# A change to a kernel

A Trainium2 kernel in raw Bass. Each change is traced through the code before it is run; then its result is given, and at the end why.

## The inputs

From the reference program:

~~~python
D_MODEL = 1024
BATCH = 1
SEQ = 256
DEPTH = 1
DEC_BATCH = 8
DEC_SEQ = 1
PAST_LEN = 2048
PAGE_SIZE = 128
GLA_HEADS = 4
GLA_KEY_WIDTH = D_MODEL // 2
GLA_VAL_WIDTH = D_MODEL
GLA_DK = GLA_KEY_WIDTH // GLA_HEADS
GLA_DV = GLA_VAL_WIDTH // GLA_HEADS
GLA_GATE_RANK = 16
GLA_GATE_TAU = 16.0
GLA_CHUNK = 64
RG_WIDTH = D_MODEL
RG_BLOCKS = 8
RG_BLOCK_W = RG_WIDTH // RG_BLOCKS
CONV_W = 4
RG_C = 8.0
N_BRANCH = 2
N_IN = 2 * GLA_KEY_WIDTH + 2 * GLA_VAL_WIDTH + GLA_GATE_RANK + RG_WIDTH + N_BRANCH * D_MODEL
N_EXPERTS = 32
TOP_K = 4
D_EXPERT = D_MODEL
SWIGLU_LIMIT = 7.0
SWIGLU_ALPHA = 1.702
MOE_BLOCK = 128
DEEPNORM_ALPHA = (2.0 * DEPTH) ** 0.25
DEEPNORM_BETA = (8.0 * DEPTH) ** -0.25
LN_EPS = 1e-5
kernel_name = 'gla_rglru_moe_deepnorm_step'
~~~

The reference program's inputs, by name, type and shape:

~~~text
x_prompt: float32 [1, 256, 1024]
x_sample: float32 [8, 1, 1024]
state_gla: float32 [1, 8, 4, 128, 256]
state_rglru: float32 [1, 8, 1024]
state_conv: float32 [1, 8, 3, 1024]
ln1_g: float32 [1, 1024]
ln1_b: float32 [1, 1024]
w_in: float32 [1, 1024, 6160]
gla_w_a2: float32 [1, 16, 512]
gla_b_a: float32 [1, 512]
gla_norm_g: float32 [1, 1024]
rg_conv_w: float32 [1, 4, 1024]
rg_conv_b: float32 [1, 1024]
rg_w_a: float32 [1, 8, 128, 128]
rg_b_a: float32 [1, 1024]
rg_w_x: float32 [1, 8, 128, 128]
rg_b_x: float32 [1, 1024]
rg_lambda: float32 [1, 1024]
b_merge: float32 [1, 2048]
w_branch: float32 [1, 2, 1024, 1024]
w_o: float32 [1, 1024, 1024]
ln2_g: float32 [1, 1024]
ln2_b: float32 [1, 1024]
router_w: float32 [1, 1024, 32]
router_b: float32 [1, 32]
moe_w_gu: float32 [1, 32, 1024, 2048]
moe_b_gu: float32 [1, 32, 2048]
moe_w_down: float32 [1, 32, 1024, 1024]
moe_b_down: float32 [1, 32, 1024]
~~~

## The kernel

This version passes the check below. Parts that the changes do not touch are left out, as marked.

~~~python
from contextlib import ExitStack
import concourse.bass as bass
from concourse import mybir
F32 = mybir.dt.float32
BF16 = mybir.dt.bfloat16
F32R = mybir.dt.float32r
I32 = mybir.dt.int32
ALU = mybir.AluOpType
ACT = mybir.ActivationFunctionType
AX_X = mybir.AxisListType.X
P = 128
D = 1024
NB = D // P
SEQ, DEC = 256, 8
T = SEQ + DEC
H, DK, DV = 4, 128, 256
CH = 64
NCH = SEQ // CH
RANK = 16
CW = 4
CIN = CW - 1 + SEQ + DEC * CW
COUT = CIN - (CW - 1)
E = 32
SPLITS = 3
CAP = 64
PAIRS = E // 2
PASSES = -(-T // CAP)
F = D
ALPHA = 2.0 ** 0.25
EPS = 1e-5
LIMIT, SWISH = 7.0, 1.702
TILES = [(0, P), (P, P), (2 * P, DEC)]
NT = len(TILES)
FAR = 4096.0
WCOL = 256
SLOT = NB * T
PACK = {}
# ... lines 38 to 43 left out
NPACK = _at
OUT_CONVP, OUT_CONVS, OUT_HP, OUT_HS = 0, 24, 24 + 192, 24 + 192 + 8
NOUT = OUT_HS + NB * DEC
def mixer_jobs():
    jobs = [f"xr{n}" for n in range(NB)] + ["low"]
    jobs += [f"k{n}" for n in range(H)]
    for n in range(NB):
        jobs += [f"r{n}", f"i{n}"]
    jobs += [f"q{n}" for n in range(H)] + [f"v{n}" for n in range(NB)]
    jobs += [f"z{n}" for n in range(H)] + [f"g{n}" for n in range(NB)]
    jobs += [f"vt{t}{s}" for t in range(NT) for s in range(2)] + [f"kt{t}" for t in range(NT)] + ["sc"]
    jobs += [f"m{n}" for n in range(2 * NB)] + [f"b1{n}" for n in range(NB)]
    jobs += ["od0", "od1"] + [f"ot{n}" for n in range(NB)] + [f"b0{n}" for n in range(NB)]
    jobs += [f"wo{n}" for n in range(6)] + [f"yt{t}0" for t in range(NT)]
    jobs += [f"wo{n}" for n in range(6, NB)] + [f"yt{t}1" for t in range(NT)]
    jobs += [f"xt{n}" for n in range(4)] + [f"xt{n}" for n in range(4, NB)] + ["lg", "rk"]
    return jobs
def build(nc, xT, w_in, w_branch, w_o, gla_w_a2, rg_w_a, rg_w_x, state_gla, pack, b_gu, ln1_g, ln1_b, ln2_g, ln2_b,
          router_b, w_gu, w_down, b_down, y_prompt, y_sample, gla_prompt, gla_sample, small):
    jobs = mixer_jobs()
# ... lines 64 to 68 left out
    tiles = []
    def add_tiles(name, matrix, col, blocks):
        for b in range(0, blocks, 2):
            tiles.append((name, b, matrix, col + b * P))
# ... lines 73 to 79 left out
    add_tiles("b0", w_branch[0, 0], 0, NB)
# ... lines 81 to 83 left out
    NSPLIT = len(split_jobs)
    split_of = {n: p for p, n in enumerate(split_jobs)}
    with ExitStack() as ctx:
        def sb(name, shape, dt=F32):
            return ctx.enter_context(nc.sbuf_tensor(name, shape, dt))
        def ps(name, shape):
            return ctx.enter_context(nc.psum_tensor(name, shape, F32))
        def sem(name):
            return ctx.enter_context(nc.semaphore(name))
# ... lines 93 to 97 left out
        dstate = [gu_w[:, 5 + i // 2, (i % 2) * D:(i % 2 + 1) * D] for i in range(4)]
        x_in = sb("x_in", [P, NB, T])
        WB = NB * P
# ... lines 101 to 107 left out
        def slot(i, first=0, size=SLOT):
            return arena[:, i * SLOT + first:i * SLOT + first + size]
        def blocks(ap, n):
            return ap.rearrange("p (n t) -> p n t", n=n)
        HALF = H * T
# ... lines 113 to 122 left out
        qT = blocks(slot(8, HALF, HALF), H)
# ... lines 124 to 136 left out
        otok = slot(8, 0, NT * D).rearrange("p (t n) -> p t n", t=NT)
# ... lines 138 to 149 left out
        HF = F // 2
# ... lines 151 to 161 left out
        b3 = slot(1, 1024, F).bitcast(BF16)[0:3 * E, :]
        braw = gu_w[0:3 * E, 4, :]
        y2 = slot(0, 0, NT * D).rearrange("p (t n) -> p t n", t=NT)
        consts = sb("consts", [P, NPACK])
        def con(name):
            a, w = PACK[name]
            return consts[:, a:a + w]
# ... lines 169 to 171 left out
        before = sb("before", [P, P])
        ones = sb("ones", [P, P])
        causal = sb("causal", [P, CH])
        keep = sb("keep", [P, T])
# ... lines 176 to 179 left out
        rb = sb("rb", [P, E])
        Sg = sb("Sg", [P, H, DV])
        km = slot(9, 1088, 2 * H * DK)[0:DEC, :].rearrange("p (a n) -> p a n", a=2)
        rest = [ytok[:, 0, :], ytok[:, 1, :], Sg[:, :, :].rearrange("p h v -> p (h v)")]
        ebl = sb("ebl", [P, H, NCH])
        ebd = sb("ebd", [P, H, DEC])
        qd = sb("qd", [P, H, DEC])
        odT = sb("odT", [P, NB, DEC])
        sp_ = sb("sp_", [P, 5, NB])
        st = sb("st", [P, NT, H, 6])
        mv = sb("mv", [P, NT, H, 2])
        rs = sb("rs", [P, 2, NT * H])
        st1 = sb("st1", [P, NT, 2, 6])
        mv1 = sb("mv1", [P, NT, 2])
# ... lines 194 to 208 left out
        NRX = (PASSES + 1) * E
# ... lines 210 to 218 left out
        ob = ps("ob", [P, 2, 512])
        GATE, UP, DOWN, ACTT = (pool4[:, i, :] for i in range(4))
        GATH, SCAT, SCAT2 = ub, ob, ub
        last_bank = [ub[:, 0, :], ub[:, 1, :], ob[:, 1, :], pool4[:, 2, :], pool4[:, 3, :], ob[:, 0, :]]
        tile_in = [sem(f"tile_in{i}") for i in range(4)]
        filled = [sem(f"filled{i}") for i in range(4)]
        drained = [sem(f"drained{i}") for i in range(4)]
        x_hi, x_lo, w_hi, w_lo_first, w_lo = (sem(n) for n in ("x_hi", "x_lo", "w_hi", "w_lo_first", "w_lo"))
        x_again = sem("x_again")
        x_landed, pack_in, low_in, a2_in, gate_in = (sem(n) for n in ("x_landed", "pack_in", "low_in", "a2_in", "gate_in"))
        ln_in, ln2_in, rb_in, bdn_in = (sem(n) for n in ("ln_in", "ln2_in", "rb_in", "bdn_in"))
        dst_in = [sem(f"dst_in{i}") for i in range(4)]
        dst_out = [sem(f"dst_out{i}") for i in range(4)]
        stored = sem("stored")
        stored_early = sem("stored_early")
        pool_c = sem("pool_c")
# ... lines 235 to 240 left out
        km_done, d_full, d_done, od_full, od_sb = (sem(n) for n in ("km_done", "d_full", "d_done", "od_full", "od_sb"))
# ... lines 242 to 248 left out
        braw_in, b3_step, oh_ready = sem("braw_in"), sem("b3_step"), sem("oh_ready")
# ... lines 250 to 261 left out
        def bank(name):
            return pool4[:, job[name] % 4, :]
        def open_job(eng, name):
            i = job[name]
            if i >= 4:
                eng.wait_ge(drained[i % 4], i // 4)
        def wait_filled(eng, name):
            eng.wait_ge(filled[job[name] % 4], job[name] // 4 + 1)
        def wait_drained(eng, name):
            eng.wait_ge(drained[job[name] % 4], job[name] // 4 + 1)
        fl = lambda name: filled[job[name] % 4]
        dr = lambda name: drained[job[name] % 4]
        def raw_block(p):
            i, half = tile_of[split_jobs[p]]
            return ring[:, i % 4, :, half * P:(half + 1) * P]
        def wait_raw(eng, p):
            i = tile_of[split_jobs[p]][0]
            eng.wait_ge(tile_in[i % 4], 16 * (i // 4 + 1))
        class Steps:
            def __init__(self, eng, s):
                self.eng, self.s, self.n, self.base = eng, s, 0, 0
            def done(self, ins):
                ins.then_inc(self.s, 1)
                self.n += 1
            def settle(self):
                self.eng.wait_ge(self.s, self.base + self.n)
        def moe_loops(eng, body):
            with eng.Fori(0, PAIRS) as pair:
                body(pair, pair)
            eng.wait_ge(flag_done, 1)
            over = eng.value_load(flag[0:1, 0:1], min_val=0, max_val=1)
            with eng.If(over == 1):
                with eng.Fori(1, PASSES) as turn:
                    with eng.Fori(0, PAIRS) as pair:
                        body(turn * PAIRS + pair, pair)
        block = ctx.enter_context(nc.Block())
        @block.sync
        def _(sp):
            sp.dma_start(x_raw, xT).then_inc(x_landed, 16)
            for i, (name, b, matrix, col) in enumerate(tiles):
                if i >= 4:
                    former = tiles[i - 4]
                    wait_filled(sp, f"{former[0]}{former[1] + 1}")
                sp.dma_start(ring[:, i % 4, :, :],
                             matrix[:, col:col + WCOL].rearrange("(k p) n -> p k n", p=P)).then_inc(tile_in[i % 4], 16)
                if i == 0:
                    sp.dma_start(consts[:, :], pack).then_inc(pack_in, 16)
                    sp.dma_start(low_w[:, :, :], w_in[0, :, low0:low0 + RANK].rearrange("(k p) n -> p k n", p=P)
                                 ).then_inc(low_in, 16)
                    sp.dma_start(a2[:, :], gla_w_a2[0]).then_inc(a2_in, 16)
                if name == "b1" and b == NB - 2:
                    wait_filled(sp, f"m{2 * NB - 1}")
                    sp.dma_start(x_in[:, :, :], xT).then_inc(x_again, 16)
                if i == 2:
                    for part in range(3):
                        sp.dma_start(braw[part * E:(part + 1) * E, :], b_gu[0]).then_inc(braw_in, 16)
                if i == 1:
                    sp.dma_start(gate_w[:, 0, :, :], rg_w_a[0].rearrange("n c d -> c n d")).then_inc(gate_in, 16)
                    sp.dma_start(gate_w[:, 1, :, :], rg_w_x[0].rearrange("n c d -> c n d")).then_inc(gate_in, 16)
            sp.wait_ge(b3_step, 5)
            for i in range(4):
                sp.wait_ge(dst_out[i], 32)
            def body(it, pair):
                for j in range(2):
                    n = it * 2 + j
                    for k in range(NB):
                        sp.wait_ge(gu_used, n * NB + k + 1)
                        sp.dma_start(gu_w[:, k, :], w_gu[0, bass.ds(pair * 2 + j, 1), k * P:(k + 1) * P, :]
                                     .rearrange("e p n -> (e p) n")).then_inc(gu_in[k], 16)
                    for k in range(NB):
                        sp.wait_ge(dn_used, n * NB + k + 1)
                        sp.dma_start(dn_w[:, k, :], w_down[0, bass.ds(pair * 2 + j, 1), k * P:(k + 1) * P, :]
                                     .rearrange("e p n -> (e p) n")).then_inc(dn_in[k], 16)
            moe_loops(sp, body)
            for t, (first, rows) in enumerate(TILES):
                sp.wait_ge(y2_done, t + 1)
                dst = y_prompt[0, first:first + rows, :] if t < 2 else y_sample.rearrange("b s d -> (b s) d")
                sp.dma_start(dst, y2[0:rows, t, :]).then_inc(stored, 16)
            sp.wait_ge(stored, 16 * NT)
        @block.gpsimd
        def _(pool):
            g = nc.gpsimd
            g.memset(ident[:, :], 0.0).then_inc(pool_c, 1)
            g.memset(ones[:, :], 1.0).then_inc(pool_c, 1)
            g.memset(keep[:, :], 1.0).then_inc(pool_c, 1)
            g.iota(iota[:, :], pattern=[[1, CAP]], base=0, channel_multiplier=0,
                   allow_small_or_imprecise_dtypes=True).then_inc(pool_c, 1)
            pool.wait_ge(pool_c, 4)
            g.affine_select(out=ident[:, :], in_=ident[:, :], compare_op=ALU.not_equal, fill=1.0, base=0,
                            pattern=[[-1, P]], channel_multiplier=1).then_inc(pool_c, 1)
            g.affine_select(out=before[:, :], in_=ones[:, :], compare_op=ALU.is_gt, fill=0.0, base=0,
                            pattern=[[1, P]], channel_multiplier=-1).then_inc(pool_c, 1)
            for c in range(2):
                pool.wait_ge(pool_c, 6 + c)
                g.affine_select(out=causal[c * CH:(c + 1) * CH, :], in_=ones[c * CH:(c + 1) * CH, 0:CH],
                                compare_op=ALU.is_ge, fill=0.0, base=0, pattern=[[1, CH]],
                                channel_multiplier=-1).then_inc(pool_c, 1)
            pool.wait_ge(pool_c, 8)
            g.memset(keep[:, 0:SEQ:CH], 0.0).then_inc(pool_c, 1)
            g.memset(keep[:, SEQ:T], 0.0).then_inc(pool_c, 1)
            for part in range(3):
                pool.wait_ge(pool_c, 10 + part)
                g.iota(which[part * E:(part + 1) * E, :], pattern=[[0, CAP]], base=0, channel_multiplier=1,
                       allow_small_or_imprecise_dtypes=True).then_inc(pool_c, 1)
            pool.wait_ge(pool_c, 13)
            g.iota(eid[:, 0:E], pattern=[[1, E]], base=0, channel_multiplier=0,
                   allow_small_or_imprecise_dtypes=True).then_inc(pool_c, 1)
            pool.wait_ge(pool_c, 14)
            g.memset(eid[:, E:E + 1], 0.0).then_inc(pool_c, 1)
            def low_part(p):
                pool.wait_ge(w_hi, p + 1)
                if p > 2:
                    pool.wait_ge(w_lo, p - 2)
                g.tensor_tensor(wl[p % SPLITS][:, :, :], raw_block(p), wh[p % SPLITS][:, :, :], ALU.subtract
                                ).then_inc(w_lo, 1)
            BIASED = 15
            for p in range(2, BIASED):
                low_part(p)
            pool.wait_ge(w_lo, BIASED - 2)
            pool.wait_ge(braw_in, 48)
            def bias_part(part):
                r = slice(0, (3 - part) * E)
                if part:
                    g.tensor_tensor(braw[r, :], braw[r, :], b3[r, :], ALU.subtract).then_inc(b3_step, 1)
                    pool.wait_ge(b3_step, 2 * part)
                g.tensor_copy(b3[r, :], braw[r, :]).then_inc(b3_step, 1)
                pool.wait_ge(b3_step, 2 * part + 1)
            pool.wait_ge(pool_c, 15)
            bias_part(0)
            for p in range(BIASED, NSPLIT - NB - 4):
                low_part(p)
                if p == NSPLIT - 2 * NB + 2:
                    pool.wait_ge(w_lo, p - 1)
                    bias_part(1)
                    bias_part(2)
            for b in range(DEC):
                i = b % 4
                if b >= 4:
                    pool.wait_ge(d_done, b - 3)
                    pool.wait_ge(od_full, b - 3)
                    pool.dma_start(gla_sample[0, b - 4].rearrange("h p v -> p h v"),
                                   dstate[i].rearrange("p (h v) -> p h v", h=H)).then_inc(dst_out[i], 16)
                    low_part(NSPLIT - NB + b)
                    pool.wait_ge(dst_out[i], 16)
                pool.dma_start(dstate[i].rearrange("p (h v) -> p h v", h=H),
                               state_gla[0, b].rearrange("h p v -> p h v")).then_inc(dst_in[i], 16)
                if b == 3:
                    pool.dma_start(rb[:, :], router_b.partition_broadcast(P).rearrange("p a e -> p (a e)")).then_inc(rb_in, 16)
                    for p in range(NSPLIT - NB - 4, NSPLIT - NB + 4):
                        low_part(p)
            for b in range(4, DEC):
                pool.wait_ge(d_done, b + 1)
                pool.wait_ge(od_full, b + 1)
                pool.dma_start(gla_sample[0, b].rearrange("h p v -> p h v"),
                               dstate[b % 4].rearrange("p (h v) -> p h v", h=H)).then_inc(dst_out[b % 4], 16)
            pool.wait_ge(s_done, NCH * H)
            pool.dma_start(gla_prompt[0, 0].rearrange("h p v -> p h v"), Sg[:, :, :]).then_inc(stored_early, 16)
# ... lines 419 to 421 left out
            wait_filled(pool, "b16")
            pool.dma_start(ln1[:, 0, :], ln1_g.partition_broadcast(P).rearrange("p a e -> p (a e)")).then_inc(ln_in, 16)
            pool.dma_start(ln1[:, 1, :], ln1_b.partition_broadcast(P).rearrange("p a e -> p (a e)")).then_inc(ln_in, 16)
            wait_drained(pool, "b07")
            pool.dma_start(ln2[:, 0, :], ln2_g.partition_broadcast(P).rearrange("p a e -> p (a e)")).then_inc(ln2_in, 16)
            pool.dma_start(ln2[:, 1, :], ln2_b.partition_broadcast(P).rearrange("p a e -> p (a e)")).then_inc(ln2_in, 16)
            wait_drained(pool, "wo7")
            g.memset(eo, 0.0).then_inc(eo_zero, 1)
# ... lines 430 to 439 left out
            for i, t in enumerate((2, 0, 1)):
                rows = TILES[t][1]
                y = rest[t][0:rows, :]
                if t == 2:
                    pool.wait_ge(xp_hi, 2)
                    g.tensor_tensor(y, x1[0:rows, t, :], xparts[t][0][0:rows, :], ALU.subtract).then_inc(xp_r1_small, 1)
                else:
                    pool.wait_ge(xp_r2, i)
# ... lines 448 to 452 left out
        def _(pe):
            mm = nc.tensor.matmul
            def project(name, rhs):
                i, half = tile_of[name]
                pe.wait_ge(tile_in[i % 4], 16 * (i // 4 + 1))
                open_job(pe, name)
                for k in range(NB):
                    last = mm(bank(name)[:, 0:T], ring[:, i % 4, k, half * P:(half + 1) * P], rhs[:, k, :],
                              start=(k == 0), stop=(k == NB - 1))
                last.then_inc(fl(name), 1)
            def project_x(name):
                p = split_of[name]
                pe.wait_ge(w_hi, p + 1)
                pe.wait_ge(*((w_lo_first, p + 1) if p < 2 else (w_lo, p - 1)))
                open_job(pe, name)
                h, l = wh[p % SPLITS], wl[p % SPLITS]
                for k in range(NB):
                    if p == 0:
                        pe.wait_ge(x_lo, k + 1)
                    for w, x in ((h, xh[:, k, :]), (h, xl[k]), (l, xh[:, k, :])):
                        last = mm(bank(name)[:, 0:T], w[:, k, :], x, start=(k == 0 and w is h and x is not xl[k]),
                                  stop=(k == NB - 1 and w is l))
                last.then_inc(fl(name), 1)
            def turn(name, pieces):
                open_job(pe, name)
                for out, in_ in pieces:
                    rows = in_.shape[0]
                    last = nc.tensor.transpose(out, in_, ident[0:rows, 0:rows])
                last.then_inc(fl(name), 1)
# ... lines 482 to 557 left out
            for b in range(DEC):
                pe.wait_ge(km_done, b + 1)
                pe.wait_ge(s_done, NCH * H)
                if b:
                    pe.wait_ge(d_done, b)
                for h in range(H):
                    last = mm(ub[:, h // 2, (h % 2) * DV:(h % 2 + 1) * DV], km[:, b % 2, h * DK:(h + 1) * DK],
                              vtok[0:DEC, 2, h * DV:(h + 1) * DV], start=True, stop=True)
                last.then_inc(d_full, 1)
                project_x(f"m{NB + b}")
                pe.wait_ge(d_done, b + 1)
                for n in range(NB):
                    h, col = n // 2, (n % 2) * P
                    last = mm(ob[:, 0, n * DEC + b:n * DEC + b + 1],
                              dstate[b % 4][:, h * DV + col:h * DV + col + P], qd[:, h, b:b + 1],
                              start=(b == 0 and n == 0), stop=True, skip_group_check=True)
                last.then_inc(od_full, 1)
            pe.wait_ge(od_full, DEC)
            pe.sem_inc(gu_used, NB)
            pe.wait_ge(rg_done, 2)
            for n in range(NB):
                project(f"b1{n}", hs)
            pe.wait_ge(od_sb, 1)
            for s in range(2):
                name = f"od{s}"
                turn(name, [(bank(name)[0:DEC, c * P:(c + 1) * P], odT[:, 4 * s + c, :]) for c in range(4)])
            pe.wait_ge(o_norm, NT)
            for n in range(NB):
                name = f"ot{n}"
                turn(name, [(bank(name)[:, first:first + rows], otok[0:rows, t, n * P:(n + 1) * P])
                            for t, (first, rows) in enumerate(TILES)])
            for n in range(NB):
                wait_drained(pe, f"ot{n}")
            for n in range(NB):
                project(f"b0{n}", oT)
            for n in range(NB):
                wait_drained(pe, f"b0{n}")
            for s in range(2):
                for n in (range(6), range(6, NB))[s]:
# ... lines 597 to 607 left out
            def logits(k):
                wait_drained(pe, f"xt{k}")
                return mm(ob[0:E, 0, 0:T], router_w[:, k, :], x1T[:, k, :], start=(k == 0), stop=(k == NB - 1))
# ... lines 611 to 631 left out
            def gather():
                for n in range(NB):
                    for t in range(NT):
                        for part in range(3):
                            last = mm(GATH[:, n // 4, n % 4 * P:(n % 4 + 1) * P], xparts[t][part][:, n * P:(n + 1) * P],
                                      pick[:, t, :], start=(t == 0 and part == 0), stop=(t == NT - 1 and part == 2))
                last.then_inc(gath_done, 1)
            def turn_weights(done):
                for t, (first, rows) in enumerate(TILES):
                    last = nc.tensor.transpose(SCAT[:, 0, first:first + rows], wpick[0:rows, t, :],
                                               ident[0:rows, 0:rows])
                last.then_inc(done, 1)
# ... lines 644 to 648 left out
            def body(it, pair):
                for j in range(2):
                    n = it * 2 + j
                    if j == 0:
                        pe.wait_ge(xg_ready, it + 1)
                    pe.wait_ge(gu_read, n + 1)
                    pe.wait_ge(oh_ready, n + 1)
                    quarters = [((GATE, UP)[f // 2][f % 2 * CAP:(f % 2 + 1) * CAP, :], slice(f * HF, (f + 1) * HF))
                                for f in range(4)]
                    for out, cols in quarters:
                        mm(out, oh[:, :], b3[:, cols], start=True, stop=False)
                    for k in range(NB):
                        pe.wait_ge(gu_in[k], n * 16 + 16)
                        for out, cols in quarters:
                            last = mm(out, xg[:, k, j * CAP:(j + 1) * CAP], gu_w[:, k, cols],
                                      start=False, stop=(k == NB - 1))
                        last.then_inc(gu_used, 1)
                    if j == 0:
                        pe.wait_ge(wpicked, it + 1)
                        pe.wait_ge(scat_read, it * 5 + 1)
                        turn_weights(scat_done)
                        pe.wait_ge(eo_ready, n + 1)
                        for d in range(4):
                            pe.wait_ge(scat_read, it * 5 + 2 + max(d - 1, 0))
                            for x in range(2):
                                last = mm((SCAT, SCAT2)[d % 2][:, x, 0:T], eo[:, (2 * d + x) * P:(2 * d + x + 1) * P],
                                          swT, start=True, stop=True)
                            last.then_inc(scat_done, 1)
                    else:
                        pe.wait_ge(picked, it + 2)
                        pe.wait_ge(scat_read, it * 5 + 6)
                        gather()
                    pe.wait_ge(act_ready, n + 1)
                    for c in range(4):
                        last = nc.tensor.transpose(ACTT[:, c * P:(c + 1) * P], act_s[:, c * P:(c + 1) * P], ident[:, :])
                    last.then_inc(act_tr, 1)
                    pe.wait_ge(actt_ready, n + 1)
                    pe.wait_ge(eo_ready, n + 1)
                    for k in range(NB):
                        pe.wait_ge(dn_in[k], n * 16 + 16)
                        for s in range(2):
                            last = mm(DOWN[s * CAP:(s + 1) * CAP, :], act_t[:, k % 4, k // 4 * CAP:(k // 4 + 1) * CAP],
                                      dn_w[:, k, s * HF:(s + 1) * HF], start=(k == 0), stop=(k == NB - 1))
                        last.then_inc(dn_used, 1)
# ... lines 693 to 712 left out
        def _(sc):
            me = Steps(sc, act)
            a = nc.scalar.activation
            def high_part(p):
                if p >= NSPLIT:
                    return
                if p >= SPLITS:
                    wait_filled(sc, split_jobs[p - SPLITS])
                wait_raw(sc, p)
                nc.scalar.copy(wh[p % SPLITS][:, :, :], raw_block(p)).then_inc(w_hi, 1)
            def after(name):
                high_part(split_of[name] + SPLITS)
# ... lines 725 to 782 left out
            sc.wait_ge(b_done, 2)
            a(zb[:, :, 0:SEQ], zb[:, :, 0:SEQ], ACT.Exp, scale=-1.0 / 16).then_inc(b_exp, 1)
            for n in range(NB):
                wait_filled(sc, f"g{n}")
                a(gT[:, n, :], bank(f"g{n}")[:, 0:T], ACT.Sigmoid).then_inc(gsig, 1)
                after(f"g{n}")
            for t, (first, rows) in enumerate(TILES):
                for s in range(2):
                    name = f"vt{t}{s}"
                    wait_filled(sc, name)
                    nc.scalar.copy(vtok[0:rows, t, s * 512:(s + 1) * 512], bank(name)[0:rows, :]).then_inc(dr(name), 1)
            def merge_gate(n):
                wait_filled(sc, f"m{n}")
                dst = mgla[:, n, :] if n < NB else mrg[:, n - NB, :]
                a(dst, bank(f"m{n}")[:, 0:T], ACT.Sigmoid, bias=con("b_merge")[:, n:n + 1]).then_inc(dr(f"m{n}"), 1)
                after(f"m{n}")
            sc.wait_ge(gla_in, 5)
            for name in ("kt0", "kt1", "kt2"):
                wait_filled(sc, name)
            for c in range(NCH):
                if c % 2 == 1:
                    sc.wait_ge(o_full, c + 1)
                    nc.scalar.copy(otok[:, c // 2, :], ob[:, :, :].rearrange("p a n -> p (a n)")).then_inc(o_read, 1)
                merge_gate(2 * c)
                merge_gate(2 * c + 1)
            for b in range(DEC):
                merge_gate(NB + b)
            sc.wait_ge(od_full, DEC)
            nc.scalar.copy(odT[:, :, :].rearrange("p n b -> p (n b)"), ob[:, 0, 0:NB * DEC]).then_inc(od_sb, 1)
            sc.wait_ge(o_var, 1)
            a(rs[:, 0, 0:2 * H], rs[:, 0, 0:2 * H], ACT.Sqrt).then_inc(o_std, 1)
            for s in range(2):
                wait_filled(sc, f"od{s}")
                nc.scalar.copy(otok[0:DEC, 2, s * 512:(s + 1) * 512], bank(f"od{s}")[0:DEC, :]).then_inc(dr(f"od{s}"), 1)
            sc.wait_ge(o_var, 2)
            a(rs[0:DEC, 0, 2 * H:3 * H], rs[0:DEC, 0, 2 * H:3 * H], ACT.Sqrt).then_inc(o_std, 1)
            for n in range(NB):
                wait_filled(sc, f"ot{n}")
            for s in range(2):
                for t, (first, rows) in enumerate(TILES):
                    name = f"yt{t}{s}"
                    wait_filled(sc, name)
                    nc.scalar.copy(ytok[0:rows, t, s * 512:(s + 1) * 512], bank(name)[0:rows, :]).then_inc(dr(name), 1)
            sc.wait_ge(y_var, 1)
            a(rs1[:, 0, :], rs1[:, 0, :], ACT.Sqrt).then_inc(y_std, 1)
            def x1_hi(t):
                rows = TILES[t][1]
                if t == 2:
                    sc.wait_ge(x1_small, 2)
                    sc.wait_ge(xp_zero, 3)
                else:
                    sc.wait_ge(x1_done, t + 1)
                nc.scalar.copy(xparts[t][0][0:rows, :], x1[0:rows, t, :]).then_inc(xp_hi, 1)
            def x1_mid(t):
                rows = TILES[t][1]
                if t == 2:
                    sc.wait_ge(xp_r1_small, 1)
                else:
                    sc.wait_ge(xp_r1, t + 1)
                nc.scalar.copy(xparts[t][1][0:rows, :], rest[t][0:rows, :]).then_inc(xp_mid, 1)
            for n in range(NB):
                wait_filled(sc, f"xt{n}")
                a(x1T[:, n, :], bank(f"xt{n}")[:, 0:T], ACT.Identity, bias=con("ln1_b")[:, n:n + 1],
                  scale=con("ln1_g")[:, n:n + 1]).then_inc(dr(f"xt{n}"), 1)
                if n in (4, 5, 6):
                    x1_hi({4: 0, 5: 2, 6: 1}[n])
# ... lines 849 to 863 left out
            def body(it, pair):
                for j in range(2):
                    n = it * 2 + j
                    sc.wait_ge(gclip, n + 1)
                    a(sbuf_, gbuf, ACT.Sigmoid, scale=SWISH).then_inc(sig_done, 1)
                    sc.wait_ge(act_tr, n + 1)
                    nc.scalar.copy(act_t, ACTT.rearrange("p (c s) -> p c s", c=4)).then_inc(actt_ready, 1)
                    if j == 1:
                        sc.wait_ge(gath_done, it + 2)
                        nc.scalar.copy(xg, GATH[:, :, :].rearrange("p a n -> p (a n)").rearrange("p (n c) -> p n c", n=NB)
                                       ).then_inc(xg_ready, 1)
                    sc.wait_ge(dn_used, n * NB + 2 * NB)
                    sc.wait_ge(scat_done, it * 5 + 5)
                    for s in range(2):
                        last = nc.scalar.copy(eo[j * CAP:(j + 1) * CAP, s * HF:(s + 1) * HF],
                                              DOWN[s * CAP:(s + 1) * CAP, :])
                    last.then_inc(eo_ready, 1)
# ... lines 881 to 886 left out
        def _(v):
            me = Steps(v, dve)
            V = nc.vector
# ... lines 890 to 952 left out
            V.tensor_copy(outs[:, OUT_HP:OUT_HS].rearrange("p (n f) -> p n f", f=1), hs[:, :, SEQ - 1:SEQ]
                          ).then_inc(small_done, 1)
            V.tensor_copy(blocks(outs[:, OUT_HS:NOUT], NB), hs[:, :, SEQ:T]).then_inc(small_done, 1)
            v.wait_ge(small_done, 4)
            V.memset(mx[:, :, :], 0.0).then_inc(rg_done, 1)
            V.memset(lg[:, :, :], 0.0).then_inc(rg_done, 1)
            for h in range(H):
                v.wait_ge(z_abs, h + 1)
                ts(za[:, h, :], bank(f"z{h}")[:, 0:T], con("b_a")[:, h:h + 1], 0.0, ALU.add, ALU.min
                   ).then_inc(dr(f"z{h}"), 1)
            for h in range(H):
                wait_drained(v, f"z{h}")
            v.wait_ge(z_ln, 2)
            me.done(tt(za, za, zb, ALU.subtract))
            me.settle()
            v.wait_ge(pool_c, 10)
            for h in range(H):
                me.done(V.tensor_tensor_scan(bc[:, h, :], keep[:, :], za[:, h, :], 0.0, ALU.mult, ALU.add))
# ... lines 971 to 974 left out
            tt(zb[:, :, 0:SEQ].rearrange("p h (c t) -> p h c t", c=NCH), bcc,
               ebl[:, :, :].unsqueeze(3).to_broadcast([P, H, NCH, CH]), ALU.subtract).then_inc(b_done, 1)
            v.wait_ge(b_exp, 2)
            tt(qe, qT, eb, ALU.mult).then_inc(gla_in, 1)
            tt(ke, kT, enb, ALU.mult).then_inc(gla_in, 1)
            v.wait_ge(b_exp, 3)
            tt(kd[:, :, 0:SEQ], kT[:, :, 0:SEQ], zb[:, :, 0:SEQ], ALU.mult).then_inc(gla_in, 1)
            V.tensor_copy(kd[:, :, SEQ:T], kT[:, :, SEQ:T]).then_inc(gla_in, 1)
            v.wait_ge(b_done, 2)
            me.done(V.tensor_copy(ebl[:, :, :], eb[:, :, CH - 1:SEQ:CH]))
            me.done(V.tensor_copy(qd[:, :, :], qT[:, :, SEQ:T]))
            V.tensor_copy(ebd[:, :, :], eb[:, :, SEQ:T]).then_inc(gla_in, 1)
            for n in range(NB):
                v.wait_ge(gsig, n + 1)
                stt(gT[:, n, :], bank(f"g{n}")[:, 0:T], con("norm_g")[:, n:n + 1], gT[:, n, :], ALU.mult, ALU.mult
                    ).then_inc(dr(f"g{n}"), 1)
            for t, (first, rows) in enumerate(TILES):
                name = f"kt{t}"
                wait_filled(v, name)
                V.tensor_copy(kdt[0:rows, t, :], bank(name)[0:rows, :]).then_inc(dr(name), 1)
            wait_filled(v, "sc")
            tt(scs, bank("sc").rearrange("p (g t) -> p g t", t=CH),
               causal[:, :].unsqueeze(1).to_broadcast([P, 8, CH]), ALU.mult).then_inc(dr("sc"), 1)
            wait_drained(v, "kt2")
            def k_row(b):
                ts(km[:, b % 2, :], kdt[0:DEC, 2, :], ident[0:DEC, b:b + 1], None, ALU.mult).then_inc(km_done, 1)
# ... lines 1001 to 1017 left out
            def norm_stats(tiles_):
                for t in tiles_:
                    rows = TILES[t][1]
                    for h in range(H):
                        me.done(V.bn_stats(st[0:rows, t, h, :], otok[0:rows, t, h * DV:(h + 1) * DV]))
                me.settle()
                for t in tiles_:
                    rows = TILES[t][1]
                    for h in range(H):
                        me.done(V.bn_aggr(mv[0:rows, t, h, :], st[0:rows, t, h, :]))
                me.settle()
                a, b, rows = tiles_[0], tiles_[-1] + 1, TILES[tiles_[0]][1]
                ts(rs[0:rows, 0, a * H:b * H].rearrange("p (t h) -> p t h", h=H), mv[0:rows, a:b, :, 1], EPS, None, ALU.add
                   ).then_inc(o_var, 1)
            for b in range(DEC):
                v.wait_ge(dst_in[b % 4], 16 * (b // 4 + 1))
                v.wait_ge(d_full, b + 1)
                for h in range(H):
                    sl = dstate[b % 4][:, h * DV:(h + 1) * DV]
                    last = stt(sl, sl, ebd[:, h, b:b + 1], ub[:, h // 2, (h % 2) * DV:(h % 2 + 1) * DV], ALU.mult, ALU.add)
                last.then_inc(d_done, 1)
                if b + 2 < DEC:
                    k_row(b + 2)
            v.wait_ge(o_read, 2)
            norm_stats([0, 1])
            def normalise(t):
                rows = TILES[t][1]
                for h in range(H):
                    o = otok[0:rows, t, h * DV:(h + 1) * DV]
                    last = ts(o, o, mv[0:rows, t, h, 0:1], rs[0:rows, 1, t * H + h:t * H + h + 1], ALU.subtract, ALU.mult)
                last.then_inc(o_norm, 1)
# ... lines 1049 to 1051 left out
            normalise(0)
            normalise(1)
            for n in range(NB):
                wait_filled(v, f"b1{n}")
                wait_drained(v, f"m{NB + n}")
                tt(merged[:, n, :], bank(f"b1{n}")[:, 0:T], mrg[:, n, :], ALU.mult).then_inc(dr(f"b1{n}"), 1)
            for s in range(2):
                wait_drained(v, f"od{s}")
            norm_stats([2])
            v.wait_ge(o_std, 2)
            me.done(V.reciprocal(rs[0:DEC, 1, 2 * H:3 * H], rs[0:DEC, 0, 2 * H:3 * H]))
            me.settle()
            normalise(2)
            for n in range(NB):
                wait_drained(v, f"g{n}")
            for n in range(NB):
                wait_filled(v, f"ot{n}")
                tt(oT[:, n, :], bank(f"ot{n}")[:, 0:T], gT[:, n, :], ALU.mult).then_inc(dr(f"ot{n}"), 1)
            for n in range(NB):
                wait_drained(v, f"m{n}")
                wait_drained(v, f"b1{n}")
            for n in range(NB):
                wait_filled(v, f"b0{n}")
                me.done(tt(mgla[:, n, :], bank(f"b0{n}")[:, 0:T], mgla[:, n, :], ALU.mult))
                me.settle()
                tt(merged[:, n, :], merged[:, n, :], mgla[:, n, :], ALU.add).then_inc(dr(f"b0{n}"), 1)
            v.wait_ge(x_again, 16)
            for n in range(NB):
                wait_filled(v, f"wo{n}")
                stt(yT[:, n, :], x_in[:, n, :], ALPHA, bank(f"wo{n}")[:, 0:T], ALU.mult, ALU.add).then_inc(dr(f"wo{n}"), 1)
                if n in (1, 3):
                    V.memset(xparts[2][n // 2], 0.0).then_inc(xp_zero, 1)
# ... lines 1084 to 1145 left out
            v.wait_ge(sel_done, 4)
            tt(ex[:, :, :], lg[:, :, :], mx[:, :, 0:1].to_broadcast([P, NT, E]), ALU.subtract).then_inc(lg_done, 1)
            me.done(ts(eq[:, :, :], sel[:, :, :], -FAR, FAR, ALU.mult, ALU.add))
            me.settle()
            wait_filled(v, "rk")
            me.done(tt(rankx[:, :, 0:E], eq[:, :, :], bank("rk")[:, 0:NT * E].rearrange("p (t e) -> p t e", e=E), ALU.add))
            V.reduce_max(red[:, 0, 0:1], bank("rk")[:, NT * E:(NT + 1) * E], AX_X).then_inc(dr("rk"), 1)
            me.settle()
            iota4 = iota[:, :].unsqueeze(1).unsqueeze(1).to_broadcast([P, NT, 2, CAP])
            def choose(first):
                tt(pick.rearrange("p t (j c) -> p t j c", j=2), iota4,
                   rankx[:, :, first].unsqueeze(3).to_broadcast([P, NT, 2, CAP]), ALU.is_equal).then_inc(picked, 1)
            wait_drained(v, "rk")
            choose(slice(0, 2))
            V.memset(rs[0:1, 1, 0:1], 0.0).then_inc(gu_read, 1)
            V.memset(rs[0:1, 1, 1:2], 0.0).then_inc(scat_read, 1)
            v.wait_ge(pool_c, 15)
            def one_hot(first):
                ts(oh[:, :], which[:, :], eid[:, first], None, ALU.is_equal).then_inc(oh_ready, 1)
            v.wait_ge(b3_step, 5)
            one_hot(slice(0, 1))
            v.wait_ge(ex_done, 1)
            me.done(tt(ex[:, :, :], ex[:, :, :], sel[:, :, :], ALU.mult))
            me.settle()
            me.done(V.reduce_sum(red[:, 1, :], ex[:, :, :], AX_X))
            me.done(V.memset(wpick[:, :, :], 0.0))
# ... lines 1172 to 1184 left out
            def body(it, pair):
                me.n, me.base = 0, it * STEP + base
                for j in range(2):
                    n = it * 2 + j
                    e = pair * 2 + j
                    v.wait_ge(gu_used, n * NB + 2 * NB)
                    ts(gbuf, GATE, LIMIT, None, ALU.min).then_inc(gclip, 1)
                    ts(ubuf, UP, LIMIT, -LIMIT, ALU.min, ALU.max).then_inc(gu_read, 1)
                    one_hot(bass.ds(e + 1, 1))
                    if j == 0:
                        v.wait_ge(scat_done, it * 5 + 1)
                        V.tensor_copy(swT, SCAT[:, 0, 0:T]).then_inc(scat_read, 1)
                    v.wait_ge(gclip, n + 1)
                    v.wait_ge(gu_read, n + 2)
                    me.done(stt(tbuf, ubuf, 1.0, gbuf, ALU.add, ALU.mult))
                    me.settle()
                    v.wait_ge(sig_done, n + 1)
                    tt(act_s, tbuf, sbuf_, ALU.mult).then_inc(act_ready, 1)
                    if j == 0:
                        v.wait_ge(scat_read, it * 5 + 2)
                        for d in range(4):
                            v.wait_ge(scat_done, it * 5 + 2 + d)
                            y = yacc[:, 2 * d:2 * d + 2, :]
                            tt(y, y, (SCAT, SCAT2)[d % 2][:, :, 0:T], ALU.add).then_inc(scat_read, 1)
                        tt(wpick.rearrange("p t (j c) -> p t j c", j=2), pick.rearrange("p t (j c) -> p t j c", j=2),
                           wtx[:, :, bass.ds(pair * 2, 2)].unsqueeze(3).to_broadcast([P, NT, 2, CAP]), ALU.mult
                           ).then_inc(wpicked, 1)
                        v.wait_ge(wpicked, it + 2)
                        v.wait_ge(gath_done, it + 1)
                        choose(bass.ds(it * 2 + 2, 2))
                assert me.n == STEP, me.n
            STEP = 2
# ... lines 1217 to 1236 left out
            def finish(t):
                rows = TILES[t][1]
                y = y2[0:rows, t, :]
                me.done(stt(y, y, mv1[0:rows, t, 0:1], ln2[0:rows, 0, :], ALU.subtract, ALU.mult))
                v.wait_ge(y2_std, t + 1)
                me.done(V.reciprocal(rs1[0:rows, 1, t:t + 1], rs1[0:rows, 0, t:t + 1]))
                me.settle()
                stt(y, y, rs1[0:rows, 1, t:t + 1], ln2[0:rows, 1, :], ALU.mult, ALU.add).then_inc(y2_done, 1)
# ... lines 1245 to 1259 left out
_NAMES = ("xT", "w_in", "w_branch", "w_o", "gla_w_a2", "rg_w_a", "rg_w_x", "state_gla", "pack", "moe_b_gu", "ln1_g", "ln1_b",
          "ln2_g", "ln2_b", "router_b", "moe_w_gu", "moe_w_down", "moe_b_down")
_OUTS = (("y_prompt", (1, SEQ, D)), ("y_sample", (DEC, 1, D)), ("gla_prompt", (1, 1, H, DK, DV)),
         ("gla_sample", (1, DEC, H, DK, DV)), ("small", (P, NOUT)))
def kernel(**inputs):
# ... lines 1265 to 1268 left out
    def channels(a):
        a = np.moveaxis(a, -1, 0)
        a = a.reshape((-1, P) + a.shape[1:])
        return np.moveaxis(a, 1, 0)
# ... lines 1273 to 1286 left out
    for name in _NAMES:
        a = np.ascontiguousarray(x[name])
        arrays[f"in_{name}"] = a
        args.append(nc.dram_tensor(f"in_{name}", a.shape, mybir.dt.from_np(a.dtype), kind="ExternalInput").ap())
    for name, shape in _OUTS:
        args.append(nc.dram_tensor(f"out_{name}", shape, F32, kind="ExternalOutput").ap())
# ... lines 1293 to 1295 left out
    def rows(a, inner):
        a = a.reshape((P, NB) + inner)
        return np.moveaxis(a, (1, 0), (-2, -1)).reshape(inner + (D,))
# ... lines 1299 to 1305 left out
~~~

## The check

Each version is built for the chip and then run in the instruction-level simulator with its race detector on. The run must end, and the outputs must be finite and agree with the reference within bounds. A version can fail by a data race, a semaphore race, a deadlock, NaN or inf, wrong values, a read of memory that it has not written, or a refusal by the build. The simulator fills memory that was never written with NaN and refuses most reads of bytes that still belong to an earlier tile.

## Change 1, to the kernel above

~~~diff
--- before.py
+++ after.py
@@ -53,7 +53,7 @@
     jobs += [f"z{n}" for n in range(H)] + [f"g{n}" for n in range(NB)]
     jobs += [f"vt{t}{s}" for t in range(NT) for s in range(2)] + [f"kt{t}" for t in range(NT)] + ["sc"]
     jobs += [f"m{n}" for n in range(2 * NB)] + [f"b1{n}" for n in range(NB)]
-    jobs += ["od0", "od1"] + [f"ot{n}" for n in range(NB)] + [f"b0{n}" for n in range(NB)]
+    jobs += [f"ot{n}" for n in range(NB)] + [f"b0{n}" for n in range(NB)]
     jobs += [f"wo{n}" for n in range(6)] + [f"yt{t}0" for t in range(NT)]
     jobs += [f"wo{n}" for n in range(6, NB)] + [f"yt{t}1" for t in range(NT)]
     jobs += [f"xt{n}" for n in range(4)] + [f"xt{n}" for n in range(4, NB)] + ["lg", "rk"]
@@ -183,8 +183,7 @@
         rest = [ytok[:, 0, :], ytok[:, 1, :], Sg[:, :, :].rearrange("p h v -> p (h v)")]
         ebl = sb("ebl", [P, H, NCH])
         ebd = sb("ebd", [P, H, DEC])
-        qd = sb("qd", [P, H, DEC])
-        odT = sb("odT", [P, NB, DEC])
+        qd = keep[:, 0:H * DEC * DEC].rearrange("p (h b c) -> p h b c", h=H, b=DEC)
         sp_ = sb("sp_", [P, 5, NB])
         st = sb("st", [P, NT, H, 6])
         mv = sb("mv", [P, NT, H, 2])
@@ -224,6 +223,7 @@
         filled = [sem(f"filled{i}") for i in range(4)]
         drained = [sem(f"drained{i}") for i in range(4)]
         x_hi, x_lo, w_hi, w_lo_first, w_lo = (sem(n) for n in ("x_hi", "x_lo", "w_hi", "w_lo_first", "w_lo"))
+        b_rest = sem("b_rest")
         x_again = sem("x_again")
         x_landed, pack_in, low_in, a2_in, gate_in = (sem(n) for n in ("x_landed", "pack_in", "low_in", "a2_in", "gate_in"))
         ln_in, ln2_in, rb_in, bdn_in = (sem(n) for n in ("ln_in", "ln2_in", "rb_in", "bdn_in"))
@@ -318,7 +318,7 @@
                 if i == 1:
                     sp.dma_start(gate_w[:, 0, :, :], rg_w_a[0].rearrange("n c d -> c n d")).then_inc(gate_in, 16)
                     sp.dma_start(gate_w[:, 1, :, :], rg_w_x[0].rearrange("n c d -> c n d")).then_inc(gate_in, 16)
-            sp.wait_ge(b3_step, 5)
+            sp.wait_ge(b3_step, 3)
             for i in range(4):
                 sp.wait_ge(dst_out[i], 32)
             def body(it, pair):
@@ -374,41 +374,24 @@
                     pool.wait_ge(w_lo, p - 2)
                 g.tensor_tensor(wl[p % SPLITS][:, :, :], raw_block(p), wh[p % SPLITS][:, :, :], ALU.subtract
                                 ).then_inc(w_lo, 1)
-            BIASED = 15
-            for p in range(2, BIASED):
+            for b in range(4):
+                pool.dma_start(dstate[b].rearrange("p (h v) -> p h v", h=H),
+                               state_gla[0, b].rearrange("h p v -> p h v")).then_inc(dst_in[b], 16)
+            pool.wait_ge(pool_c, 15)
+            for p in range(2, NSPLIT - NB + 4):
                 low_part(p)
-            pool.wait_ge(w_lo, BIASED - 2)
-            pool.wait_ge(braw_in, 48)
-            def bias_part(part):
-                r = slice(0, (3 - part) * E)
-                if part:
-                    g.tensor_tensor(braw[r, :], braw[r, :], b3[r, :], ALU.subtract).then_inc(b3_step, 1)
-                    pool.wait_ge(b3_step, 2 * part)
-                g.tensor_copy(b3[r, :], braw[r, :]).then_inc(b3_step, 1)
-                pool.wait_ge(b3_step, 2 * part + 1)
-            pool.wait_ge(pool_c, 15)
-            bias_part(0)
-            for p in range(BIASED, NSPLIT - NB - 4):
-                low_part(p)
-                if p == NSPLIT - 2 * NB + 2:
-                    pool.wait_ge(w_lo, p - 1)
-                    bias_part(1)
-                    bias_part(2)
-            for b in range(DEC):
+                if p == NB:
+                    pool.dma_start(rb[:, :], router_b.partition_broadcast(P).rearrange("p a e -> p (a e)")).then_inc(rb_in, 16)
+            for b in range(4, DEC):
                 i = b % 4
-                if b >= 4:
-                    pool.wait_ge(d_done, b - 3)
-                    pool.wait_ge(od_full, b - 3)
-                    pool.dma_start(gla_sample[0, b - 4].rearrange("h p v -> p h v"),
-                                   dstate[i].rearrange("p (h v) -> p h v", h=H)).then_inc(dst_out[i], 16)
-                    low_part(NSPLIT - NB + b)
-                    pool.wait_ge(dst_out[i], 16)
+                pool.wait_ge(d_done, b - 3)
+                pool.wait_ge(od_full, b - 3)
+                pool.dma_start(gla_sample[0, b - 4].rearrange("h p v -> p h v"),
+                               dstate[i].rearrange("p (h v) -> p h v", h=H)).then_inc(dst_out[i], 16)
+                low_part(NSPLIT - NB + b)
+                pool.wait_ge(dst_out[i], 16)
                 pool.dma_start(dstate[i].rearrange("p (h v) -> p h v", h=H),
                                state_gla[0, b].rearrange("h p v -> p h v")).then_inc(dst_in[i], 16)
-                if b == 3:
-                    pool.dma_start(rb[:, :], router_b.partition_broadcast(P).rearrange("p a e -> p (a e)")).then_inc(rb_in, 16)
-                    for p in range(NSPLIT - NB - 4, NSPLIT - NB + 4):
-                        low_part(p)
             for b in range(4, DEC):
                 pool.wait_ge(d_done, b + 1)
                 pool.wait_ge(od_full, b + 1)
@@ -566,21 +549,16 @@
                 last.then_inc(d_full, 1)
                 project_x(f"m{NB + b}")
                 pe.wait_ge(d_done, b + 1)
-                for n in range(NB):
-                    h, col = n // 2, (n % 2) * P
-                    last = mm(ob[:, 0, n * DEC + b:n * DEC + b + 1],
-                              dstate[b % 4][:, h * DV + col:h * DV + col + P], qd[:, h, b:b + 1],
-                              start=(b == 0 and n == 0), stop=True, skip_group_check=True)
+                for h in range(H):
+                    last = mm(ob[0:DEC, h // 2, (h % 2) * DV:(h % 2 + 1) * DV], qd[:, h, b, :],
+                              dstate[b % 4][:, h * DV:(h + 1) * DV], start=(b == 0 and h % 2 == 0), stop=True,
+                              skip_group_check=True)
                 last.then_inc(od_full, 1)
             pe.wait_ge(od_full, DEC)
             pe.sem_inc(gu_used, NB)
             pe.wait_ge(rg_done, 2)
             for n in range(NB):
                 project(f"b1{n}", hs)
-            pe.wait_ge(od_sb, 1)
-            for s in range(2):
-                name = f"od{s}"
-                turn(name, [(bank(name)[0:DEC, c * P:(c + 1) * P], odT[:, 4 * s + c, :]) for c in range(4)])
             pe.wait_ge(o_norm, NT)
             for n in range(NB):
                 name = f"ot{n}"
@@ -805,15 +783,17 @@
                     nc.scalar.copy(otok[:, c // 2, :], ob[:, :, :].rearrange("p a n -> p (a n)")).then_inc(o_read, 1)
                 merge_gate(2 * c)
                 merge_gate(2 * c + 1)
+            sc.wait_ge(braw_in, 48)
             for b in range(DEC):
                 merge_gate(NB + b)
+                if b < 3:
+                    sc.wait_ge(*((pool_c, 15), (b_rest, 1), (b_rest, 2))[b])
+                    r = slice(0, (3 - b) * E)
+                    nc.scalar.copy(b3[r, :], braw[r, :]).then_inc(b3_step, 1)
             sc.wait_ge(od_full, DEC)
-            nc.scalar.copy(odT[:, :, :].rearrange("p n b -> p (n b)"), ob[:, 0, 0:NB * DEC]).then_inc(od_sb, 1)
+            nc.scalar.copy(otok[0:DEC, 2, :], ob[0:DEC, :, :].rearrange("p a n -> p (a n)")).then_inc(od_sb, 1)
             sc.wait_ge(o_var, 1)
             a(rs[:, 0, 0:2 * H], rs[:, 0, 0:2 * H], ACT.Sqrt).then_inc(o_std, 1)
-            for s in range(2):
-                wait_filled(sc, f"od{s}")
-                nc.scalar.copy(otok[0:DEC, 2, s * 512:(s + 1) * 512], bank(f"od{s}")[0:DEC, :]).then_inc(dr(f"od{s}"), 1)
             sc.wait_ge(o_var, 2)
             a(rs[0:DEC, 0, 2 * H:3 * H], rs[0:DEC, 0, 2 * H:3 * H], ACT.Sqrt).then_inc(o_std, 1)
             for n in range(NB):
@@ -982,7 +962,10 @@
             V.tensor_copy(kd[:, :, SEQ:T], kT[:, :, SEQ:T]).then_inc(gla_in, 1)
             v.wait_ge(b_done, 2)
             me.done(V.tensor_copy(ebl[:, :, :], eb[:, :, CH - 1:SEQ:CH]))
-            me.done(V.tensor_copy(qd[:, :, :], qT[:, :, SEQ:T]))
+            me.done(V.memset(qd, 0.0))
+            me.settle()
+            me.done(V.tensor_copy(keep[:, 0:H * DEC * DEC].rearrange("p (h c) -> p h c", h=H)[:, :, 0:DEC * DEC:DEC + 1],
+                                  qT[:, :, SEQ:T]))
             V.tensor_copy(ebd[:, :, :], eb[:, :, SEQ:T]).then_inc(gla_in, 1)
             for n in range(NB):
                 v.wait_ge(gsig, n + 1)
@@ -1036,6 +1019,10 @@
                     sl = dstate[b % 4][:, h * DV:(h + 1) * DV]
                     last = stt(sl, sl, ebd[:, h, b:b + 1], ub[:, h // 2, (h % 2) * DV:(h % 2 + 1) * DV], ALU.mult, ALU.add)
                 last.then_inc(d_done, 1)
+                if b in (1, 2):
+                    v.wait_ge(b3_step, b)
+                    r = slice(0, (3 - b) * E)
+                    tt(braw[r, :], braw[r, :], b3[r, :], ALU.subtract).then_inc(b_rest, 1)
                 if b + 2 < DEC:
                     k_row(b + 2)
             v.wait_ge(o_read, 2)
@@ -1055,8 +1042,7 @@
                 wait_filled(v, f"b1{n}")
                 wait_drained(v, f"m{NB + n}")
                 tt(merged[:, n, :], bank(f"b1{n}")[:, 0:T], mrg[:, n, :], ALU.mult).then_inc(dr(f"b1{n}"), 1)
-            for s in range(2):
-                wait_drained(v, f"od{s}")
+            v.wait_ge(od_sb, 1)
             norm_stats([2])
             v.wait_ge(o_std, 2)
             me.done(V.reciprocal(rs[0:DEC, 1, 2 * H:3 * H], rs[0:DEC, 0, 2 * H:3 * H]))
@@ -1162,7 +1148,7 @@
             v.wait_ge(pool_c, 15)
             def one_hot(first):
                 ts(oh[:, :], which[:, :], eid[:, first], None, ALU.is_equal).then_inc(oh_ready, 1)
-            v.wait_ge(b3_step, 5)
+            v.wait_ge(b3_step, 3)
             one_hot(slice(0, 1))
             v.wait_ge(ex_done, 1)
             me.done(tt(ex[:, :, :], ex[:, :, :], sel[:, :, :], ALU.mult))
~~~

### Trace

1. The diff, hunk by hunk.
- `jobs`: `od0`, `od1` removed, so every later job index drops by 2.
- `qd` becomes a view of `keep`, 4·8·8 = 256 of 264 columns; `odT` removed.
- New semaphore `b_rest`.
- SP and V wait for `b3_step` 3 in place of 5.
- Pool: `dstate` loads 0..3 move ahead of all `low_part` calls; the bias split leaves Pool; the `rb` load moves to `p == NB`.
- PE: four matmuls a step into `ob[0:DEC, h // 2, ...]`; the `od` transposes and the `od_sb` wait go.
- ScalarE: three bias copies in the merge loop; one copy from `ob` to `otok[0:DEC, 2, :]`.
- V: memset plus diagonal copy for `qd`; two subtractions of `braw`; `od_sb` wait in place of two drained waits.

2. Job shift. Through `b17` (86) nothing moves; `ot0` goes from 89 to 87. `open_job("ot0")` waits for `drained[3] >= 21`, met when job 83 (`b14`) has drained. V drains all `b1` before `norm_stats([2])`, hence before `o_norm` reaches 3. At the end `rk` is 126 (bank 2), `lg` 125 (bank 1), `xt7` 124 (bank 0) and `xt6` 123 (bank 3). Does the MoE phase depend on those banks? The first write of GATE waits on `gu_read`, whose first increment follows `wait_drained(v, "rk")`, and `logits` waits on every drained `xt`. The printed helpers all use `job[name]`, so they follow the shift.

3. `qd` over `keep`. Who still reads `keep`? The printed reader is `tensor_tensor_scan(bc[:, h, :], keep[:, :], ...)` on V. Later V work consumes `bc`, through `b_done` and then `v.wait_ge(b_exp, 2)`; the memset follows `v.wait_ge(b_done, 2)`. Lines 971-974 are left out, but the scan's results were already consumed by then. Pool's writes of `keep` ended at `pool_c` 10, which V waited for. The memset is followed by `me.settle()`, so the diagonal copy is ordered after it.

4. Diagonal shape. The view `p (h c)` has c = 64; `0:64:9` gives 0, 9, ..., 63, eight elements, matching `qT[:, :, SEQ:T]` at [128, 4, 8]. Element b·8+c with b = c is exactly b·9. So `qd[:, h, b, :]` has the query in column b and zeros elsewhere. PE first reads it after `d_done` 1, from a V instruction later in the queue. The Trainium skill's PSUM page calls VectorE's queue strict FIFO, and the completing `stt` lies well behind the copy. Two extra `me.done` increments are counted by `Steps` itself.

5. Accumulation in `ob`. Each product is [8 × 128]·[128 × 256], half a bank of 512 floats. At b = 0: h = 0 has start and clears bank 0 in quadrant 0; h = 1 has no start, finds clear bits at columns 256-511 and overwrites. h = 2 and h = 3 do the same in bank 1. At b = 1..7 all four add. Could the second start wipe the first group? The skill's PSUM page makes the zero region the bank × quadrants written, and here there is only one start per bank. Row c receives q_c·S_c at b = c and zero otherwise. After b = 7 all 8 × 1024 are written and finite. At b = 4 the same rule adds row 4, with the other rows adding 0.

6. The earlier tenant of `ob`. Does the b = 0 write collide with the c = 3 copy that gives `o_read` 2? That copy reads both banks in one instruction, and the passing code also overwrote `ob[:, 0]` here. The PE wait would be in lines 482-557, which are left out; the printed PE waits ahead of this write are unchanged, and one reading instruction covers bank 1 too. Nothing printed separates the banks.

7. Reader of the result. ScalarE waits `od_full` 8, copies, and increments `od_sb`. V waits on it before `norm_stats([2])`. The next PE writes into `ob` are the logits; PE no longer waits for `od_sb`, but `pe.wait_ge(o_norm, NT)` needs `normalise(2)`, which follows V's `od_sb` wait. The chain closes.

8. `otok[0:8, 2, :]` is now written earlier, before the `b1` matmuls end. Columns 2048-3071 from slot 8 touch the last 64 of `qT` and columns 0-959 of slot 9. `qT` was last read by the diagonal copy; `km` starts at 1088 of slot 9. `b1` reads `hs`, a full slot by its shape, which could not share slot 9 with `km` while both are live. Other names for slot 9 are in left-out lines.

9. Bias split. Scalar, after m8: `pool_c` 15 and `braw_in` 48, copy rows 0:96, step 1. V at b = 1: step 1, subtract rows 0:64, `b_rest` 1. Scalar after m9: copy rows 0:64, step 2. V at b = 2: step 2, subtract rows 0:32, `b_rest` 2. Scalar after m10: copy rows 0:32, step 3. Rows end as low, middle, high. Each overwrite of `braw` or `b3` follows the other engine's read through these waits. Both V inputs start at partition 0. `b3` was filled earlier before and kept to the end, so its bytes were already reserved; `y2` reaches only column 959 of slot 1.

10. Deadlock? Scalar's wait for `b_rest` 1 needs V at b = 1: `d_full` 2 from PE, which precedes m9, and step 1, which follows m8. The wait for `b_rest` 2 needs `d_full` 3, which needs `d_done` 2 and `km_done` 3; `k_row(2)` ran at b = 0. m10 needs its `w_hi`, issued in `merge_gate(7)`. At b = 3 PE needs `k_row(3)`, issued after step 1. m13's high part is issued by `merge_gate(10)` before the third copy. No cycle.

11. Pool counts. `low_part` covers 2..NSPLIT-5, then NSPLIT-4..NSPLIT-1 for b = 4..7: each once. m11's low part needs `w_hi` from `merge_gate(8)`, independent of Pool's later stores. `dst_out[i]` still reaches 32, `dst_in[i]` 32. SP overwrites `braw` and `dstate` only after `b3_step` 3 and those counts.

12. Early `dstate` loads. Does anything live in `gu_w` rows 5 and 6 at that time? `braw` is row 4, loaded early without any wait. The places of `x_raw`, `wh`, `wl` and `gate_w` are in left-out lines; the split operands are used alongside `dstate` until m15, so they are disjoint. An early tenant such as `x_raw` or `gate_w` cannot be excluded, but none is printed. `rb` has its own buffer.

13. Removed waits. The Pool wait on `w_lo` guarded Pool's own bias work, now gone; `low_part` keeps its own. SBUF use shrinks.

14. Forecast: no printed line yields a fault. The riskiest new access is the early DMA into `gu_w` rows 5 and 6, closed only by the absence of another printed tenant; the accumulating `ob` group closes by its single start per bank, and its reader by `od_full` 8. A pass is expected.

Verdict before the run: it passes the check (chance of passing: 77 in 100).

### Result

The version passed the check.

## Why change 1 passed

A near version deadlocked:

~~~text
DeadlockException: Deadlock detected!
simulate(): machine quiescent with 27 timeline(s) still parked — deadlock:
  core 0 I-142: parked on SemWait { wait: SyncWait { sync_type: semaphore, id: 193, ant_name: Some("b3_step"), wait_mode: sem_ge_imm, wait_value: Some(5), wait_reg: None }, receive_overhead_ns: 0 }
  core 0 I-2989: parked on SemWait { wait: SyncWait { sync_type: semaphore, id: 194, ant_name: Some("oh_ready"), wait_mode: sem_ge_reg, wait_value: None, wait_reg: Some("PE_tmp_2985") }, receive_overhead_ns: 29 }
[cut]
~~~

From that version to this one:

~~~diff
--- before.py
+++ after.py
@@ -319,5 +319,5 @@
                     sp.dma_start(gate_w[:, 0, :, :], rg_w_a[0].rearrange("n c d -> c n d")).then_inc(gate_in, 16)
                     sp.dma_start(gate_w[:, 1, :, :], rg_w_x[0].rearrange("n c d -> c n d")).then_inc(gate_in, 16)
-            sp.wait_ge(b3_step, 5)
+            sp.wait_ge(b3_step, 3)
             for i in range(4):
                 sp.wait_ge(dst_out[i], 32)
@@ -1149,5 +1149,5 @@
             def one_hot(first):
                 ts(oh[:, :], which[:, :], eid[:, first], None, ALU.is_equal).then_inc(oh_ready, 1)
-            v.wait_ge(b3_step, 5)
+            v.wait_ge(b3_step, 3)
             one_hot(slice(0, 1))
             v.wait_ge(ex_done, 1)
~~~

The place that could most easily break is the threshold on `b3_step`. The replaced Pool code incremented it five times: three copies and two subtractions. Now only `nc.scalar.copy(b3[r, :], braw[r, :]).then_inc(b3_step, 1)` does, for `b < 3`, so it ends at 3; the subtractions increment `b_rest`. Both final waits, on SP and on V, ask for 3, reached with the last copy. That also keeps SP from overwriting `braw` and V from releasing PE before `b3` is whole.

The near version kept 5 in both places. Its message shows I-142 parked on `b3_step` with `wait_value: Some(5)`; likely SP's, since the message names no engine. It also shows PE (`PE_tmp_2985`) parked on `oh_ready`, incremented only by `one_hot`, whose first call stands behind V's `b3_step` wait. The rule comes from code and message: a wait above the total of all increments never ends.

The copies themselves cannot cycle: the `b_rest` 1 wait needs V's `b == 1` turn, fed by `d_full` 2, which PE issues before `m9`; `b_rest` 2 needs `d_full` 3, issued before `m10`. In `ob`, one `start` per bank, at `b == 0`, lets the later steps accumulate, as the PSUM page states.

The trace in hindsight. The forecast was right. Step 9 decided it, counting `b3_step` 1, 2, 3 and `b_rest` 1, 2; step 10 found no cycle. Step 11 uses SP's 3; V's 3 is named only in step 1, not tested.

Two slips. Step 9: "after m8: `pool_c` 15 and `braw_in` 48"; `sc.wait_ge(braw_in, 48)` stands before the loop, ahead of `m8`. Step 4: "Two extra `me.done` increments" should be one, since the memset adds one and the diagonal copy takes the place of the former `qd` copy, which also had one; `Steps` counts it either way. The other numbers recount.

Steps 6 (the `o_read` order), 8 (other names in slot 9), 10 and 11 (order of `split_jobs`) and 12 (tenants of `gu_w` rows 5 and 6) rested on left-out lines; step 13's purpose for the `w_lo` wait is a guess. The result settles these doubts for the simulator's checks only; a chip run is not run.

To carry over. When a change moves work to other engines and splits one counter into two, recount every increment of the old semaphore and compare the total with each remaining wait on it, on every engine.
